# A change to a kernel

A Trainium2 kernel in raw Bass. Each change is traced through the code before it is run; then its result is given, and at the end why.

## The inputs

From the reference program:

~~~python
D_MODEL = 2048
BATCH = 1
SEQ = 256
DEPTH = 1
HEAD_DIM = 128
N_HEADS = D_MODEL // HEAD_DIM
N_FOX_HEADS = N_HEADS // 2
N_NSA_HEADS = N_HEADS - N_FOX_HEADS
NSA_GROUP = 4
NSA_KV_HEADS = N_NSA_HEADS // NSA_GROUP
D_MIX = (N_FOX_HEADS + N_NSA_HEADS) * HEAD_DIM
CMP_BLOCK = 32
CMP_STRIDE = 16
SLC_BLOCK = 64
SLC_TOPK = 16
WINDOW = 512
Q_BLOCK = 128
D_FF = -(-8 * D_MODEL // (3 * 256)) * 256
RMS_EPS = 1e-6
NEG_INF = -1e30
FORCE_SCORE = 1e9
FOX_W = N_FOX_HEADS * HEAD_DIM
NSA_W = N_NSA_HEADS * HEAD_DIM
KV_W = NSA_KV_HEADS * HEAD_DIM
IN_SPLITS = (FOX_W, FOX_W, FOX_W, N_FOX_HEADS, NSA_W, KV_W, KV_W, KV_W, KV_W, KV_W, KV_W, 3 * N_NSA_HEADS)
IN_WIDTH = sum(IN_SPLITS)
N_ATTN_HEADS = 8
ATTN_WIDTH = N_ATTN_HEADS * HEAD_DIM
N_CONV_GROUPS = 8
CONV_CH = N_CONV_GROUPS * HEAD_DIM
MIX_WIDTH = ATTN_WIDTH + CONV_CH
IN_COLS = 3 * ATTN_WIDTH + 2 * CONV_CH
CONV_K = 31
MOBA_BLOCK = 256
MOBA_TOPK = 3
Q_CHUNK = 128
N_MOD = 6
LN_EPS = 1e-5
NEG_INF_2 = -1e30
def setup_inputs(seed=0):
    out = dict(first_inputs(seed))
    for name, value in second_inputs(seed + 1).items():
        if name != "x":
            out[name + "_2"] = value
    return out
def setup_inputs(seed=0):
    import zlib
    import numpy as np
    out = dict(_drawn_inputs(seed))
    spreads = {}
    factors = {'attn_norm': 4.545,
     'fox_q_norm': 8.0,
     'fox_k_norm': 8.0,
     'nsa_q_norm': 8.0,
     'cmp_k_norm': 8.0,
     'slc_k_norm': 8.0,
     'win_k_norm': 8.0,
     'cmp_pos_k': 28.553,
     'cmp_pos_v': 7.786,
     'ffn_norm': 3.858,
     'mix_pre_g_2': 8.0,
     'mix_post_g_2': 181.127,
     'conv_b_2': 57.04,
     'conv_ln_g_2': 171.843,
     'conv_ln_b_2': 179.377,
     'ffn_pre_g_2': 182.105,
     'ffn_post_g_2': 200.0}
    for name, (base, spread) in spreads.items():
        noise = np.random.default_rng([zlib.crc32(name.encode()), seed]).standard_normal(out[name].shape)
        drawn = base * np.exp(spread * noise) if base else spread * noise
        out[name] = __import__('jax').numpy.asarray(drawn.astype(out[name].dtype))
    for name, factor in factors.items():
        out[name] = (out[name] * factor).astype(out[name].dtype)
    return out
~~~

## The kernel

This version passes the check below. Parts that the changes do not touch are left out, as marked.

~~~python
def build_two_blocks(nc, io, out):
    import concourse.bass as bass
    from concourse import mybir
    from contextlib import ExitStack
    F32, F32R = mybir.dt.float32, mybir.dt.float32r
    ACT = mybir.ActivationFunctionType
    ALU = mybir.AluOpType
    AX = mybir.AxisListType
    P = 128
    T, D = io["x"].shape[1], io["x"].shape[2]
    TT = T // P
    KD = D // P
# ... lines 13 to 17 left out
    CW = 512
    HPC = CW // HD
    KPU = 2
    NU = KD // KPU
    RAW_SLOTS, SPLIT_SLOTS = 4, 4
    SCALE = HD ** -0.5
    CMP_STRIDE, CMP_BLOCK = 16, io["cmp_pos_k"].shape[1]
    N_CMP = T // CMP_STRIDE - 1
    CONV_K, CONV_CH = io["conv_w_2"].shape[1], io["conv_w_2"].shape[2]
    CONV_G = CONV_CH // P
    BIG = 1e30
    TAB = T + P
    def wview(name):
        return io[name][0].rearrange("(k p) n -> p k n", p=P)
    W = {n: wview(n) for n in ("w_in", "w_out", "w_gate", "w_up", "w_down",
                               "w_in_2", "w_out_2", "w_gate_2", "w_up_2", "w_down_2", "ada_w_2")}
    def at(base, r, stride):
        return base if r is None else r * stride + base
    pos = {"C": 0, "U": 0, "R": 0, "A": 0}
    pending = []
    def chunk(w, n0, st, prev=None, k0=0, nu=NU, n_step=0, ada=None, **more):
        c = dict(w=w, n0=n0, n_step=n_step, st=st, prev=prev, k0=k0, nu=nu, C=pos["C"], U=pos["U"],
                 R=pos["R"], ada=None, keep=pending.pop() if pending else None, **more)
        if ada is not None and ada["half"] == 1:
            pending.append(dict(kind=ada["kind"], dst=ada["dst"], blk=ada["blk"]))
        if ada is not None:
            c["ada"] = dict(ada, A=pos["A"])
            pos["A"] += 4
        pos["C"] += 1
        pos["U"] += nu
        pos["R"] += nu
        return c
    o_ff = 3 * FOX_H * HD
    o_qn = o_ff + FOX_H
    o_kv = o_qn + NSA_H * HD
    o_gt = o_kv + 6 * NSA_G * HD
    N_SMALL = FOX_H + 3 * NSA_H
    IN1 = [(0, ("normed", "fq", 0)), (CW, ("normed", "fq", 4)), (2 * CW, ("normed", "fk", 0)),
           (3 * CW, ("normed", "fk", 4)), (4 * CW, ("value", "fv", 0)),
           (o_qn, ("normed", "nq", 0)), (o_qn + CW, ("normed", "nq", 4)), (o_kv, ("plain", "kcvc", 0)),
           (o_kv + CW, ("kv", "ks", 0)), (o_kv + 2 * CW, ("kv", "kw", 0)),
           (5 * CW, ("value", "fv", 4))]
    S_IN1 = []
    prev = None
    for n0, cons in IN1:
        S_IN1.append(chunk("w_in", n0, "act", prev))
        prev = cons
    LAST1 = prev
    SMALL_OUT = 5
    assert IN1[SMALL_OUT - 1][1][0] == "value"
    R_CMP = pos["R"]
    N_CMPU = 2 * 4
    ADA_AT = (1, 2, 5, 6)
    ADA_LATE = (4, 5, 6, 7)
    EARLY = 3
    pos["R"] += N_CMPU
    U_CMP = pos["U"]
    ada_blk = [0]
    def ada_pair(kind, col, dst, step=0, n=1):
        b = ada_blk[0]
        ada_blk[0] += n
        return [dict(kind=kind, col=col, dst=dst, blk=b, half=h, step=step) for h in range(2)]
    def out_pairs(w, dst, prev, ada, first):
        got = []
        for p in range(2):
            a = ada[p] or [None, None]
            for h in range(2):
                n = 2 * p + h
                got.append(chunk(w, n * CW, "mid", prev, ada=a[h], first=first if n == 0 else None))
                prev = ("add", dst, n, *(("sum", 1) if dst == "x" else ("gated_copy", 3)))
        return got, prev
    S_OUT1, prev = out_pairs("w_out", "x", None,
                             [ada_pair("row", 4 * CW * 2, 0), ada_pair("row", 4 * CW * 2 + CW, CW)], "mix1")
    LAST_OUT1 = prev
    KEEP_OUT1 = pending.pop()
    def ffn(tag, dst, ada_list, f):
        steps, prev, pair0 = [], None, f * (FF // CW)
        groups = [4, 4, 3]
        assert sum(groups) * CW == FF
        done = 0
        al = list(ada_list)
# ... lines 99 to 105 stand in the diff
                    assert all(blocks[q + 1][1] - blocks[q][1] == st and blocks[q + 1][0] == blocks[q][0]
                               for q in range(trips - 1))
                    a = ada_pair(blocks[0][0], blocks[0][1], blocks[0][2], st, trips)
                col = (done + j) * CW
                q = pair0 + done + j
                a1 = chunk("w_gate" + tag, col, "act", prev, n_step=CW, ada=a[0])
                a2 = chunk("w_up" + tag, col, "act", ("gate", q), n_step=CW, ada=a[1])
                if trips > 1:
                    for k, m in (("C", 2), ("U", 2 * NU), ("R", 2 * NU)):
                        pos[k] += m * (trips - 1)
                    if a[0]:
                        pos["A"] += 8 * (trips - 1)
                        pending[0]["blk"] += trips - 1
                        pending[0]["dst"] += (trips - 1) * (4 if a[0]["kind"] == "col" else CW)
                    else:
                        assert a1["keep"] is None
                return [a1, a2], ("up", q, 4 * j)
            body, nxt = pair(0, 1, prev)
            steps += body
# ... lines 125 to 131 stand in the diff
                    body, _ = pair(j, trips, nxt)
                    steps.append(dict(loop=trips, body=body))
                else:
                    body, _ = pair(j, 1, nxt)
                    steps += body
                j += trips
                nxt = ("up", pair0 + done + j - 1, 4 * (j - 1))
            prev = nxt
            kc = 4 * n
            for p in range(2):
                a = [None, None]
                if al:
                    k_, c_, d_ = al.pop(0)
                    a = ada_pair(k_, c_, d_)
                for h in range(2):
                    m = 2 * p + h
                    steps.append(chunk("w_down" + tag, m * CW, "mid", prev, k0=4 * done, nu=kc // KPU, ada=a[h],
                                       pairs=pair0 + done + n, first="ffn" if m == 0 else None))
                    how = ("copy" if dst == "y" and g == 0 else "part", None)
                    if g == len(groups) - 1:
                        how = ("sum", 2) if dst == "x" else ("gated_sum", 5)
                    prev = ("add", dst, m, *how)
            done += n
# ... lines 155 to 161 stand in the diff
           (0, ("plain", "mq", 0)), (CW, ("plain", "mq", 4)), (2 * CW, ("plain", "mk", 0)),
           (3 * CW, ("plain", "mk", 4)), (4 * CW, ("value", "mv", 0)), (5 * CW, ("value", "mv", 4))]
    S_IN2 = []
    prev = None
    CONV_POOL = [1, 2, 3]
    CONV_DVE = [g for g in range(CONV_G) if g not in CONV_POOL]
    CONV_A, CONV_B = 3, 5
    CONV_CUT = 128
    early = [(k, g) for k in range(CONV_K) for g in CONV_DVE + CONV_POOL[-1:] if g < 4]
    late = [(k, g) for k in range(CONV_K) for g in CONV_DVE if g >= 4]
    for i, (n0, cons) in enumerate(IN2):
        cv = []
        if CONV_A <= i < CONV_B:
            per = -(-len(early) // (CONV_B - CONV_A))
            cv = early[(i - CONV_A) * per:(i - CONV_A + 1) * per]
        if i >= CONV_B:
            per = -(-len(late) // (len(IN2) - CONV_B))
            cv = late[(i - CONV_B) * per:(i - CONV_B + 1) * per]
# ... lines 180 to 188 stand in the diff
    TURNS = [c for _, c in IN1 if c[0] != "value"] + [c for _, c in IN2 if c[0] not in ("value", "keep_a")]
    NORMED = [c for _, c in IN1 if c[0] in ("normed", "kv")]
    consumer_of = {}
    def note(steps, last):
        for s in steps:
            for trip in range(s.get("loop", 1)):
                for c in s.get("body", [s]):
                    p = c["prev"]
                    C = c["C"] + 2 * trip
                    if p:
                        consumer_of[C - 1] = (p[0], p[1] + trip) if p[0] in ("gate", "up") else p
        consumer_of[C] = last
    note(S_IN1, LAST1)
    note(S_OUT1, LAST_OUT1)
    note(S_FFN1, LAST_FFN1)
    note(S_IN2, LAST2)
    note(S_OUT2, LAST_OUT2)
    note(S_FFN2, LAST_FFN2)
    READ, n_free = {}, [0, 0]
    for C in range(len(consumer_of)):
        p = consumer_of[C]
        if p[0] in ("gate", "up", "glu"):
            READ[C] = (p[0], 2 * p[1] + 2)
        else:
            n_free[C % 2] += 1
            READ[C] = (("free", C % 2), n_free[C % 2])
    JOBS = []
    for h in range(FOX_H):
        JOBS.append(dict(q="fq", k="fk", v="fv", h=h, kv=h, o=h, chunk=h, first=True, last=True, gate=None,
                         table="mask", decay=True, cmp=False))
    for h in range(NSA_H):
        for b, (k, vv) in enumerate((("ks", "vs"), ("kw", "vw"))):
            JOBS.append(dict(q="nq", k=k, v=vv, h=h, kv=h // HPG, o=FOX_H + h, chunk=FOX_H + h, first=b == 0,
                             last=b == 1, gate=3 * h + 1 + b, table="alibi", decay=False, cmp=b == 1))
    N_JOB1, N_OUT_1 = len(JOBS), FOX_H + NSA_H
    for h in range(8):
        JOBS.append(dict(q="mq", k="mk", v="mv", h=h, kv=h, o=N_OUT_1 + h, chunk=h, first=True, last=True,
                         gate=None, table="mask2", decay=False, cmp=False))
    top = ExitStack()
    with top:
        def sb(name, shape, dt=F32, scope=None, side=None):
            kw = {"side": side} if side else {}
            return (scope or top).enter_context(nc.sbuf_tensor(name, shape, dt, **kw))
        def sem(name):
            return top.enter_context(nc.semaphore(name))
        x_res = sb("x_res", [P, TT, D])
        mid_hi = sb("mid_hi", [P, KD, T], F32R)
        mid_lo = sb("mid_lo", [P, KD, T], F32R)
        raw = sb("raw", [P, RAW_SLOTS, KPU, CW])
        w_hi = sb("w_hi", [P, SPLIT_SLOTS, KPU, CW], F32R)
        w_lo = sb("w_lo", [P, SPLIT_SLOTS, KPU, CW], F32R)
        ysb = sb("ysb", [P, TT, CW])
        zsb = sb("zsb", [P, TT, CW])
        ident = sb("ident", [P, P])
        ones = sb("ones", [P, P])
        consts = sb("consts", [P, 4])
        cols = sb("cols", [P, P])
        pos_cols = sb("pos_cols", [P, 2 * CMP_BLOCK])
        conv_w_cols = sb("conv_w_cols", [P, CONV_G, CONV_K + 1])
        q_gain = sb("q_gain", [P, 2])
        norm_scale = sb("norm_scale", [P, 4, KD])
        norm_shift = sb("norm_shift", [P, 4, KD])
        mod_cols = sb("mod_cols", [P, 4 * KD])
        c_act = sb("c_act", [P, KD])
        sq_sum = sb("sq_sum", [P, 6, TT, D // CW])
        mean_sq = sb("mean_sq", [P, 6, TT])
        std = sb("std", [P, 6, TT])
        rstd = sb("rstd", [P, 6, TT])
        head_ss = sb("head_ss", [P, TT * HPC])
        head_std = sb("head_std", [P, TT * HPC])
        head_rstd = sb("head_rstd", [P, TT * HPC])
        ada_bias = sb("ada_bias", [P, CW])
        right = ExitStack()
        act_hi = sb("act_hi", [P, KD, T], F32R, right, "right")
        act_lo = sb("act_lo", [P, KD, T], F32R, right, "right")
        right.close()
        right = ExitStack()
# ... lines 266 to 321 left out
        gate_row1 = sb("gate_row1", [P, D], F32, B)
# ... lines 323 to 338 left out
        y_acc = sb("y_acc", [P, TT, D], F32, Ds)
        gate_row2 = sb("gate_row2", [P, D], F32, Ds)
# ... lines 341 to 356 left out
        ss_act, ms_ready, std_ready, rstd_ready = (sem("ss_act"), sem("ms_ready"), sem("std_ready"),
                                                   sem("rstd_ready"))
# ... lines 359 to 370 left out
        ada_bias_loaded, ada_used, ada_summed, ada_out = (sem("ada_bias_loaded"), sem("ada_used"),
                                                          sem("ada_summed"), sem("ada_out"))
# ... lines 373 to 392 left out
        def wait_read(eng, C, r=None):
            key, value = READ[C]
            eng.wait_ge(READ_SEM[key], at(value, r, 2))
# ... lines 396 to 407 left out
        def keep(eng, prev, t, put, done):
# ... lines 409 to 416 left out
            elif kind == "plain" and prev[1] == "kcvc":
                put(heads["kc"][:, :, cols_t], v(0, 2), 1.0)
                put(heads["vc"][:, :, cols_t], v(2, 4), 1.0).then_inc(done, 1)
            elif kind == "plain":
# ... lines 421 to 427 left out
        def squares(i):
            return i * TT * (D // CW) - (D // CW if i else 0)
# ... lines 430 to 438 left out
        def _(sp):
# ... lines 440 to 470 left out
            def load(c, r):
                for u in range(c["nu"]):
# ... lines 473 to 483 left out
                    ada_at = ADA_LATE if c is S_OUT2[0] else ADA_AT
# ... lines 485 to 488 left out
            run(S_IN1, sp, load)
# ... lines 490 to 502 left out
            def load_out1(c, r):
                if c is c0:
# ... lines 505 to 520 left out
            run(S_FFN1, sp, load)
            run(S_IN2, sp, load)
            run(S_OUT2, sp, load)
# ... lines 524 to 526 left out
            run(S_FFN2, sp, load)
            for t in range(TT):
                for h in range(2):
                    sp.wait_ge(x_updated, 4 * (TT + t) + 2 * h + 2)
                    sp.dma_start(out[0, t * P:(t + 1) * P, h * D // 2:(h + 1) * D // 2],
                                 x_res[:, t, h * D // 2:(h + 1) * D // 2]).then_inc(out_stored, 16)
            sp.wait_ge(out_stored, 16 * 2 * TT)
        @block.gpsimd
        def _(pool):
# ... lines 536 to 574 left out
            for blk in (blk_k, blk_v):
                pads = blk[:, :, :].rearrange("p l (g n) -> p l g n", g=NSA_G)[:, :, :, N_CMP:]
# ... lines 577 to 601 left out
        def _(pe):
# ... lines 603 to 651 left out
            def consume(prev, C, r):
                if prev is None or prev[0] in ("value", "keep_a", "add", "gate"):
# ... lines 654 to 677 left out
            def gemm(c, r, before=lambda u: None, after=lambda u: None):
# ... lines 679 to 681 left out
                for u in range(nu):
# ... lines 683 to 687 left out
                    if c.get("first") == "mix2" and u < NU - CONV_G // KPU:
                        pe.wait_ge(o_lo, N_OUT_1 + KPU * (u + 1))
                    if c.get("first") == "mix2" and u >= NU - CONV_G // KPU:
                        pe.wait_ge(ln_lo, 1 if u < NU - CONV_G // KPU // 2 else 2)
                    if c.get("first") == "ffn":
# ... lines 693 to 709 left out
                    if c is S_IN1[SMALL_OUT] and u == 6:
                        small_fold()
                    if c is S_IN1[SMALL_OUT + 2] and u == 3:
# ... lines 713 to 719 left out
                    if a and a["half"] == 1 and u == 5:
                        pe.wait_ge(ada_used, at(2 * (a["A"] + 4), r, 16))
                        if a["blk"] >= 1:
                            pe.wait_ge(ada_out, at(a["blk"], r, 1))
# ... lines 724 to 741 left out
                            pe.matmul(s[:, c0:c0 + n], decay[:, t * P:(t + 1) * P],
                                      minus_eye[:, h:h + 1].to_broadcast([FOX_H, n]), start=False, stop=False)
                            ins = pe.matmul(s[:, c0:c0 + n], ident[0:FOX_H, h:h + 1].to_broadcast([FOX_H, P]),
                                            decay[:, 0:n], start=False, stop=True)
                    ins.then_inc(scored, 1)
                def turn(j):
                    pe.wait_ge(scaled, 2 * j + 2)
                    if j - j0 >= 2:
                        pe.wait_ge(p_out, j - 1)
                    for c in range(3):
                        ins = pe.transpose(bank[2 + j % 2][:, c * P:(c + 1) * P], prob[:, j % 2, c * P:(c + 1) * P],
                                           ident[:, :])
                    ins.then_inc(p_turned, 1)
                def values(j):
                    b = JOBS[j]
                    o = bank[4 + b["o"] % 2]
                    pe.wait_ge(p_out, j + 1)
                    if b["first"] and j > j0 and b["o"] - JOBS[j0]["o"] >= 2:
                        pe.wait_ge(o_lo, b["o"] - 1)
                    v = vals[b["v"]]
                    pT = probT[:, j % 2, :]
                    pe.matmul(o[:, 0:T], v[:, 0, b["kv"], :], pT[:, 0:T], start=b["first"], stop=False)
                    ins = pe.matmul(o[:, P:T], v[:, 1, b["kv"], :], pT[:, T:TAB], start=False, stop=b["last"] and not b["cmp"])
                    if b["cmp"]:
                        pe.wait_ge(cmp_pT_out, 1)
                        r0 = 32 * (b["h"] % 4)
                        ins = pe.matmul(o[:, 0:T], vcmp[r0:r0 + 32, b["kv"], :],
                                        cmp_probT[r0:r0 + 32, b["h"] // 4, :], start=False, stop=True)
                    ins.then_inc(pv_done, 1)
                for i in range(j0, j1 + 3):
                    if i < j1:
                        scores(i)
                    if j0 + 2 <= i < j1 + 2:
                        turn(i - 2)
                    if i >= j0 + 3:
                        values(i - 3)
                    hook(i)
            first_gemm(S_IN1[0], 0)
            run(S_IN1[1:], pe, gemm)
            consume(LAST1, C_IN1, None)
            wait_read(pe, C_IN1 - 2)
            wait_read(pe, C_IN1 - 1)
            pe.wait_ge(decay_ready, 1)
            pe.wait_ge(turn_out_a, len(IN1) - 2)
            pe.wait_ge(turn_out_d, len(IN1) - 2)
            def compressed(i):
                if i in (-1, 0):
                    kind, blk = i + 1, (blk_k, blk_v)[i + 1]
                    pe.wait_ge(blk_zero, kind + 1)
                    pe.wait_ge(blk_ready, kind + 1)
                    for j in range(4):
                        R = R_CMP + 4 * kind + j
                        pe.wait_ge(raw_loaded[R % RAW_SLOTS], 16 * (R // RAW_SLOTS + 1))
                        w = raw[:, R % RAW_SLOTS].rearrange("p a n -> p (a n)")
                        for l in range(8):
                            ins = pe.matmul(MISC[kind][0:64, 0:HD], blk[:, 8 * j + l, :], w[:, l * HD:(l + 1) * HD],
                                            start=(j + l == 0), stop=(j == 3 and l == 7))
                        ins.then_inc(cmp_used, 1)
                if i == 1:
                    pe.wait_ge(kc_n, 1)
                    pe.transpose(MISC[0][:, T:T + 64], kcn[:, :], ident[0:64, 0:64]).then_inc(kc_turned, 1)
                if i == 3:
                    pe.wait_ge(kc_ready, 1)
                    pe.wait_ge(vc_ready, 1)
                    for h in range(NSA_H):
                        for t in range(TT):
                            g = h // HPG
                            c0 = (t * NSA_H + h) * 32
                            ins = pe.matmul(MISC[1][:, c0:c0 + 32], heads["nq"][:, h, t * P:(t + 1) * P],
                                            kcmpT[:, 32 * g:32 * g + 32], start=True, stop=True)
                    ins.then_inc(cmp_scored, 1)
                if i == 8:
                    pe.wait_ge(cmp_p, 1)
                    for hh in range(2):
                        for t in range(TT):
                            src = cmp_prob[:, t * NSA_H + hh * 4:t * NSA_H + hh * 4 + 4, :].rearrange(
                                "p h n -> p (h n)")
                            ins = pe.transpose(MISC[0][:, (hh * TT + t) * P:(hh * TT + t + 1) * P], src, ident[:, :])
# ... lines 820 to 835 stand in the diff
                if i == N_JOB1 + 2:
                    pe.wait_ge(conv_pool, 1)
                    pe.wait_ge(conv_dve, len(early) + len(late))
                    for g in range(CONV_G):
                        ins = pe.matmul(MISC[0][:, 0:T], ones[:, :], convT[:, g, :], start=(g == 0),
                                        stop=(g == CONV_G - 1))
                    ins.then_inc(ln_sum, 1)
                if i == N_JOB1 + 5:
                    pe.wait_ge(ln_sq, 1)
                    for g in range(CONV_G):
                        ins = pe.matmul(MISC[1][:, 0:T], ones[:, :], conv_sq[:, g, :], start=(g == 0),
                                        stop=(g == CONV_G - 1))
                    ins.then_inc(ln_var, 1)
            attend(N_JOB1, len(JOBS), cost2, prob2, probT2, layer_norm)
            run(S_OUT2, pe, gemm)
            first_gemm(S_FFN2[0], 3)
            run(S_FFN2[1:], pe, gemm)
        @block.scalar
        def _(act):
            chain = [0]
            def link(ins):
                chain[0] += 1
                ins.then_inc(chain_a, 1)
                act.wait_ge(chain_a, chain[0])
            n_sq = [0]
            def square(i, t, q, src):
                act.activation(ysb[:, 0, :], src, ACT.Square, accum_out=sq_sum[:, i, t, q:q + 1]).then_inc(ss_act, 1)
                n_sq[0] += 1
                act.wait_ge(ss_act, n_sq[0])
            def root_table():
                link(act.activation(head_std[:, 0:1], consts[:, 2:3], ACT.Sqrt))
            def root(i):
                act.wait_ge(ms_ready, i + 1)
                act.activation(std[:, i, :], mean_sq[:, i, :], ACT.Sqrt, bias=consts[:, 0:1],
                               scale=1.0 / D).then_inc(std_ready, 1)
            def rows(i, i_stat):
                j = i % NU
                act.wait_ge(rstd_ready, i_stat + 1)
                if i >= 2:
                    act.wait_ge(xn_turned, i - 1)
                act.activation(ysb[:, i % 2, 0:KPU * P], x_res[:, 0, j * KPU * P:(j + 1) * KPU * P], ACT.Copy,
                               scale=rstd[:, i_stat, 0:1]).then_inc(xn_ready_a, 1)
            def first_split(c, n, i_stat):
                def norm_hi(j):
                    i = n * NU + j
                    act.wait_ge(full_ready, i + 1)
                    act.activation(act_hi[:, KPU * j:KPU * j + KPU, :].rearrange("p k t -> p (k t)"),
                                   zsb[:, i % 2, :], ACT.Copy).then_inc(act_hi_done, 1)
                def before(u):
                    if u + 1 < NU:
                        rows(n * NU + u + 1, i_stat)
                    if u >= 1:
                        norm_hi(u - 1)
                    if n == 0 and u == 1:
                        act.wait_ge(small_loaded, 32)
                        act.activation(ws[:, :, 0, :], w_small[:, :, :], ACT.Copy).then_inc(ws_split_hi, 1)
                rows(n * NU, i_stat)
                split(c, None, before)
                norm_hi(NU - 1)
            def pre(prev, C, r):
                if prev is None:
                    return
                A_, free = acc(C - 1), acc_free[(C - 1) % 2]
                kind = prev[0]
                if kind == "gate":
                    q = prev[1]
                    if q >= 1:
                        act.wait_ge(h_ready, at(2 * q, r, 2))
                    for t in range(TT):
                        ins = act.activation(ysb[:, t, :], A_[t][:, :], ACT.Silu).then_inc(sig_ready, 1)
                elif kind == "add" and prev[4] is not None:
                    _, dst, n, how, i = prev
                    for t in range(TT):
                        if how == "gated_copy":
                            square(i, t, n, A_[t][:, :])
                        else:
                            wait_read(act, C - 1)
                            d = x_res if dst == "x" else y_acc
                            square(i, t, n, d[:, t, n * CW:(n + 1) * CW])
                elif kind == "value":
# ... lines 916 to 920 left out
                elif kind == "keep_a":
# ... lines 922 to 927 left out
                elif kind == "glu":
                    for t in range(TT):
                        act.activation(zsb[:, t, :], A_[t][:, :], ACT.Sigmoid).then_inc(glu_sig, 1)
                elif kind == "plain":
# ... lines 932 to 938 left out
                elif kind in ("normed", "kv"):
# ... lines 940 to 952 left out
            def post(prev, C, r):
                if prev is None or prev[0] in ("value", "keep_a", "add", "gate"):
# ... lines 955 to 967 left out
            def split(c, r, before=lambda u: None, units=None):
                for u in units or range(c["nu"]):
# ... lines 970 to 976 left out
                    if u == 3:
                        pre(c["prev"], c["C"], r)
                    if c is S_IN1[SMALL_OUT] and u == 6:
                        act.wait_ge(cols_ready, 2)
                        act.activation(c_act[:, :], cols[:, 64:64 + KD], ACT.Silu).then_inc(c_ready, 1)
                    if c is S_IN1[SMALL_OUT + 1] and u == 6:
# ... lines 983 to 1016 left out
            for q in range(D // CW):
                square(0, 0, q, x_res[:, 0, q * CW:(q + 1) * CW])
            root(0)
            first_split(S_IN1[0], 0, 0)
            run(S_IN1[1:], act, split)
            act.wait_ge(parts_used, LAST_U["in1"])
            pre(LAST1, C_IN1, None)
            post(LAST1, C_IN1, None)
# ... lines 1025 to 1043 left out
            pre(LAST_OUT1, LAST_C["out1"], None)
            root(1)
            first_split(S_FFN1[0], 1, 1)
            run(S_FFN1[1:], act, split)
            root_table()
            pre(LAST_FFN1, LAST_C["ffn1"], None)
            root(2)
            first_split(S_IN2[0], 2, 2)
            run(S_IN2[1:], act, split)
            act.wait_ge(parts_used, LAST_U["in2"])
            pre(LAST2, LAST_C["in2"], None)
            post(LAST2, LAST_C["in2"], None)
            def layer_norm(i):
# ... lines 1057 to 1063 left out
                early_split(S_OUT2[0], i, len(JOBS))
# ... lines 1065 to 1076 left out
            split(S_OUT2[0], None, before=conv_hi, units=range(EARLY, NU))
            run(S_OUT2[1:], act, split)
            root_table()
            act.wait_ge(parts_used, LAST_U["out2"])
            pre(LAST_OUT2, LAST_C["out2"], None)
            root(3)
            for t in range(TT):
                for q in range(D // CW):
# ... lines 1085 to 1087 left out
            first_split(S_FFN2[0], 3, 4)
            run(S_FFN2[1:], act, split)
            root_table()
            pre(LAST_FFN2, LAST_C["ffn2"], None)
            root(5)
        @block.vector
        def _(dve):
# ... lines 1095 to 1144 left out
            def pre(prev, C, r):
                if prev is None:
# ... lines 1147 to 1157 left out
                if kind == "add":
# ... lines 1159 to 1161 left out
                    for t in range(TT):
# ... lines 1163 to 1166 left out
                        elif how == "copy":
# ... lines 1168 to 1193 left out
                elif kind == "glu":
# ... lines 1195 to 1199 left out
            def post(prev, C, r):
                if prev is None or prev[0] in ("value", "keep_a", "add", "gate"):
# ... lines 1202 to 1230 left out
            def ada_step(c, r, i):
# ... lines 1232 to 1234 left out
                for kk in range(KPU):
# ... lines 1236 to 1238 left out
                    if k == 0:
                        if a["blk"] >= 1:
                            dve.wait_ge(ada_summed, at(a["blk"], r, 1))
                        dve.wait_ge(ada_bias_loaded, at(16 * (a["blk"] + 1), r, 16))
# ... lines 1243 to 1247 left out
            def ada_keep(a, r):
                dve.wait_ge(ada_summed, at(a["blk"] + 1, r, 1))
                if a["kind"] == "col":
                    j0 = a["dst"]
                    dve.tensor_copy(mod_cols[:, bass.ds(at(j0, r, 4), 4)], MISC[0][:, 0:4]).then_inc(ada_out, 1)
                else:
                    row = gate_row1 if a["kind"] == "row" else gate_row2
                    o = row[:, bass.ds(at(a["dst"], r, CW), CW)]
                    dve.tensor_tensor(o, MISC[0][:, :], o, ALU.mult).then_inc(ada_out, 1)
            def split(c, r, before=lambda u: None, after=lambda u: None, units=None):
                nu = c["nu"]
                conv = list(c.get("conv", []))
                for u in units or range(nu):
# ... lines 1261 to 1270 left out
                    for _ in range(-(-len(conv) // (nu - u))):
                        conv_step(*conv.pop(0))
                    ada_at = ADA_LATE if c in (S_OUT1[0], S_OUT2[0]) else ADA_AT
                    if c["ada"] and u in ada_at:
                        ada_step(c, r, ada_at.index(u))
                    if u == 2 and c is S_OUT1[2]:
# ... lines 1277 to 1279 left out
                    if c is S_IN1[SMALL_OUT + 1] and u == 3:
# ... lines 1281 to 1283 left out
                    if u == 3:
                        pre(c["prev"], c["C"], r)
                    if c is S_IN1[SMALL_OUT] and u == 3:
# ... lines 1287 to 1289 left out
                    if c is S_IN1[SMALL_OUT + 1] and u == 3:
# ... lines 1291 to 1295 left out
                    if c is S_IN1[SMALL_OUT + 2] and u == 1:
# ... lines 1297 to 1302 left out
                    if c is S_IN1[SMALL_OUT + 2] and u == 6:
# ... lines 1304 to 1313 left out
            def attend(j0, j1, cost, prob, row_min, row_sum, row_inv, hook=lambda i: None):
                for i in range(j0, j1 + 4):
# ... lines 1316 to 1326 left out
                    if j0 < i <= j1:
# ... lines 1328 to 1331 left out
                        if b["gate"] is not None:
# ... lines 1333 to 1343 left out
            def gated_add(i_stat, base):
                for t in range(TT):
                    for q in range(D // CW):
                        cols_q = slice(q * CW, (q + 1) * CW)
                        dve.scalar_tensor_tensor(x_res[:, t, cols_q], y_acc[:, t, cols_q], rstd[:, i_stat, t:t + 1],
                                                 x_res[:, t, cols_q], ALU.mult, ALU.add).then_inc(x_updated, 1)
                dve.wait_ge(x_updated, base + TT * (D // CW))
            dve.wait_ge(x_loaded[1], 16)
            for q in range(D // CW):
                x_q = x_res[:, 1, q * CW:(q + 1) * CW]
                link(dve.tensor_tensor_reduce(zsb[:, 1, :], x_q, x_q, 1.0, 0.0, ALU.mult, ALU.add,
                                              sq_sum[:, 0, 1, q:q + 1]))
            mean_root(0)
            rows(0, 0)
            dve.wait_ge(cols_turned, 1)
            dve.tensor_copy(cols[:, 0:110], MISC[0][:, 0:110]).then_inc(cols_ready, 1)
            dve.tensor_copy(pos_cols[:, :], MISC[0][:, 128:192])
            dve.tensor_copy(conv_w_cols[:, :, 0:CONV_K],
                            MISC[1][:, 0:32 * CONV_G].rearrange("p (g k) -> p g k", k=32)[:, :, 0:CONV_K]).then_inc(
                cols_ready, 1)
            dve.wait_ge(cols_ready, 2)
            dve.tensor_scalar(q_gain[:, 0:1], cols[:, 80:81], -SCALE, None, ALU.mult)
            dve.tensor_scalar(q_gain[:, 1:2], cols[:, 82:83], -SCALE, None, ALU.mult)
            link(dve.tensor_copy(norm_scale[:, 0:2, :].rearrange("p n k -> p (n k)"), cols[:, 0:2 * KD]))
            dve.wait_ge(tables_made, 1)
            first_split(S_IN1[0], 0, 0)
            run(S_IN1[1:], dve, split)
            dve.wait_ge(parts_used, U_CMP)
            dve.wait_ge(gates_ready, 1)
            def compressed(i):
                if i in (-2, -1):
                    kind, blk, src = ((0, blk_k, "kc"), (1, blk_v, "vc"))[i + 2]
                    for g in range(NSA_G):
                        for j in range(2):
                            tok = heads[src][:, g, CMP_STRIDE * j:CMP_STRIDE * (j + N_CMP)].rearrange(
                                "p (n l) -> p l n", l=CMP_STRIDE)
                            pc = pos_cols[:, kind * CMP_BLOCK + 16 * j:kind * CMP_BLOCK + 16 * j + 16]
                            ins = dve.tensor_tensor(blk[:, 16 * j:16 * j + 16, 32 * g:32 * g + N_CMP], tok,
                                                    pc.unsqueeze(2).to_broadcast([P, 16, N_CMP]), ALU.add)
                    ins.then_inc(blk_ready, 1)
                early_split(S_OUT1[0], i, N_JOB1)
                if i == 0:
                    dve.wait_ge(kc_std, 1)
                    link(dve.reciprocal(kc_ss[:, 2:3], kc_ss[:, 1:2]))
                    dve.tensor_scalar(kcn[:, :], MISC[0][0:64, 0:HD], kc_ss[:, 2:3], None, ALU.mult).then_inc(kc_n, 1)
                if i == 2:
                    dve.wait_ge(cmp_used, 8)
                    dve.wait_ge(tables_made, 2)
                    for q in range(4):
                        for g in range(NSA_G):
                            ins = dve.tensor_copy(vcmp[32 * q:32 * q + 16, g, :], MISC[1][32 * g:32 * g + 16, 0:HD])
                    ins.then_inc(vc_ready, 1)
                    dve.wait_ge(kc_turned, 1)
                    dve.tensor_scalar(kcmpT[:, :], MISC[0][:, T:T + 64], cols[:, 83:84], None, ALU.mult).then_inc(
                        kc_ready, 1)
                if i == 4:
                    dve.wait_ge(cmp_scored, 1)
                    link(dve.tensor_tensor(cmp_cost[:, :, :].rearrange("p h n -> p (h n)"), MISC[1][:, :],
                                           cmp_tab[:, :, :, :].rearrange("p t h n -> p (t h n)"), ALU.add))
                    link(dve.tensor_reduce(cmp_min[:, :], cmp_cost[:, :, :], AX.X, ALU.min))
                    dve.tensor_tensor(cmp_cost[:, :, :], cmp_cost[:, :, :],
                                      cmp_min[:, :].unsqueeze(2).to_broadcast([P, TT * NSA_H, 32]),
                                      ALU.subtract).then_inc(cmp_shift, 1)
                if i == 6:
                    dve.wait_ge(cmp_exp, 1)
                    probs4 = cmp_prob[:, :, :].rearrange("p (t h) n -> p t h n", t=TT)
                    link(dve.tensor_tensor(probs4, probs4,
                                           cmp_ok[:, :, :].unsqueeze(2).to_broadcast([P, TT, NSA_H, 32]), ALU.mult))
                    link(dve.tensor_reduce(cmp_sum[:, :], cmp_prob[:, :, :], AX.X, ALU.add))
                    link(dve.tensor_scalar(cmp_sum[:, :], cmp_sum[:, :], 1e-30, None, ALU.max))
                    link(dve.reciprocal(cmp_min[:, :], cmp_sum[:, :]))
                    link(dve.tensor_tensor(cmp_min[:, :].rearrange("p (t h) -> p t h", t=TT),
                                           cmp_min[:, :].rearrange("p (t h) -> p t h", t=TT),
                                           gates[:, :, :].rearrange("p t (h b) -> p t h b", b=3)[:, :, :, 0], ALU.mult))
                    dve.tensor_tensor(cmp_prob[:, :, :], cmp_prob[:, :, :],
                                      cmp_min[:, :].unsqueeze(2).to_broadcast([P, TT * NSA_H, 32]),
                                      ALU.mult).then_inc(cmp_p, 1)
            compressed(-2)
            compressed(-1)
            attend(0, N_JOB1, cost1, prob1, row_min1, row_sum1, row_inv1, compressed)
            dve.wait_ge(c_ready, 1)
            split(S_OUT1[0], None, units=range(EARLY, NU))
# ... lines 1426 to 1434 stand in the diff
            first_split(S_FFN1[0], 1, 1)
            run(S_FFN1[1:], dve, split)
            last_add(LAST_FFN1, LAST_C["ffn1"], S_FFN1[-1]["U"] + S_FFN1[-1]["nu"], KEEP_FFN1)
            mean_root(2)
            dve.wait_ge(ada_out, 16)
            for i in range(2):
                sh, sc = 2 * i * KD, (2 * i + 1) * KD
                dve.tensor_copy(norm_shift[:, 2 + i, :], mod_cols[:, sh:sh + KD])
                link(dve.scalar_tensor_tensor(norm_scale[:, 2 + i, :], mod_cols[:, sc:sc + KD], 1.0,
                                              cols[:, (2 + i) * KD:(3 + i) * KD], ALU.add, ALU.mult))
            dve.wait_ge(uT_zero, 1)
            first_split(S_IN2[0], 2, 2)
            run(S_IN2[1:], dve, split)
            dve.wait_ge(parts_used, LAST_U["in2"])
            pre(LAST2, LAST_C["in2"], None)
            post(LAST2, LAST_C["in2"], None)
            def layer_norm(i):
                if i == N_JOB1 + 3:
                    dve.wait_ge(ln_sum, 1)
                    link(dve.tensor_scalar(conv_mu[:, :], MISC[0][:, 0:T], 1.0 / CONV_CH, None, ALU.mult))
                    dve.tensor_tensor(convT[:, :, :], convT[:, :, :],
                                      conv_mu[:, :].unsqueeze(1).to_broadcast([P, CONV_G, T]),
                                      ALU.subtract).then_inc(ln_d, 1)
                early_split(S_OUT2[0], i, len(JOBS))
                if i == len(JOBS) + 1:
                    dve.wait_ge(ln_std, 1)
                    dve.reciprocal(conv_rs[:, :], conv_rs[:, :]).then_inc(ln_d, 1)
                if i == len(JOBS) + 3:
                    dve.wait_ge(ln_d, 2)
                    for half in range(2):
                        part = convT[:, half * CONV_G // 2:(half + 1) * CONV_G // 2, :]
                        dve.tensor_tensor(part, part, conv_rs[:, :].unsqueeze(1).to_broadcast([P, CONV_G // 2, T]),
                                          ALU.mult).then_inc(ln_y, 1)
            def conv_lo(u):
                if u in (EARLY + 1, EARLY + 3):
                    half = (u - EARLY) // 2
                    k0, k1 = half * CONV_G // 2, (half + 1) * CONV_G // 2
                    dve.wait_ge(ln_hi, half + 1)
                    dve.tensor_tensor(mid_lo[:, CONV_G + k0:CONV_G + k1, :], convT[:, k0:k1, :],
                                      mid_hi[:, CONV_G + k0:CONV_G + k1, :].bitcast(F32), ALU.subtract).then_inc(
                        ln_lo, 1)
# ... lines 1476 to 1482 stand in the diff
            dve.wait_ge(gate_loaded, 32)
            first_split(S_FFN2[0], 3, 4)
            run(S_FFN2[1:], dve, split)
            last_add(LAST_FFN2, LAST_C["ffn2"], S_FFN2[-1]["U"] + S_FFN2[-1]["nu"])
            mean_root(5)
            dve.wait_ge(y_gated, TT * (D // CW))
            gated_add(5, TT * (D // CW))
INPUTS = ["x", "attn_norm", "w_in", "fox_forget_bias", "fox_q_norm", "fox_k_norm", "nsa_q_norm", "cmp_k_norm",
          "slc_k_norm", "win_k_norm", "cmp_pos_k", "cmp_pos_v", "cmp_w_k", "cmp_w_v", "w_out", "ffn_norm",
          "w_gate", "w_up", "w_down", "c_2", "ada_w_2", "ada_b_2", "mix_pre_g_2", "mix_post_g_2", "w_in_2",
          "conv_w_2", "conv_b_2", "conv_ln_g_2", "conv_ln_b_2", "w_out_2", "ffn_pre_g_2", "ffn_post_g_2",
          "w_gate_2", "w_up_2", "w_down_2"]
def kernel(**inputs):
    import numpy as np
    import concourse.bacc as bacc
    from concourse import mybir
    from concourse.bass_utils import run_bass_kernel_spmd
    nc = bacc.Bacc("TRN2", target_bir_lowering=False, num_devices=1)
    arrays, io = {}, {}
    for name in INPUTS:
        a = np.ascontiguousarray(inputs[name])
        arrays[f"in_{name}"] = a
        io[name] = nc.dram_tensor(f"in_{name}", a.shape, mybir.dt.from_np(a.dtype), kind="ExternalInput").ap()
    shape = inputs["x"].shape
    out = nc.dram_tensor("out_x", shape, mybir.dt.float32, kind="ExternalOutput").ap()
    build_two_blocks(nc, io, out)
    r = run_bass_kernel_spmd(nc, [arrays], core_ids=[0])
    return r.results[0]["out_x"]
~~~

## The check

Each version is built for the chip and then run in the instruction-level simulator with its race detector on. The run must end, and the outputs must be finite and agree with the reference within bounds. A version can fail by a data race, a semaphore race, a deadlock, NaN or inf, wrong values, a read of memory that it has not written, or a refusal by the build. The simulator fills memory that was never written with NaN and refuses most reads of bytes that still belong to an earlier tile.

## Change 1, to the kernel above

~~~diff
--- before.py
+++ after.py
@@ -99,7 +99,9 @@
         for g, n in enumerate(groups):
             def pair(j, trips, prev):
                 a = [None, None]
-                if al:
+                if al and al[0] is None:
+                    al.pop(0)
+                elif al:
                     blocks = [al.pop(0) for _ in range(min(trips, len(al)))]
                     assert len(blocks) == trips
                     st = blocks[1][1] - blocks[0][1] if trips > 1 else 0
@@ -125,7 +127,7 @@
             j = 1
             while j < n:
                 trips = 1
-                while j + trips < n and (not al or (len(al) > trips and al[trips][0] == al[0][0]
+                while j + trips < n and (not al or pending and (len(al) > trips and al[trips][0] == al[0][0]
                                          and al[trips][1] - al[trips - 1][1] == CW)):
                     trips += 1
                 if trips > 1:
@@ -155,7 +157,7 @@
         return steps, prev
     col_blocks = [("col", part * D + q * CW, (i * 4 + q) * 4) for i, part in enumerate((0, 1, 3, 4))
                   for q in range(4)]
-    S_FFN1, LAST_FFN1 = ffn("", "x", col_blocks + [("row", 2 * D + 2 * CW, 2 * CW)], 0)
+    S_FFN1, LAST_FFN1 = ffn("", "x", [None] + col_blocks, 0)
     KEEP_FFN1 = pending.pop()
     IN2 = [(3 * 1024, ("keep_a", 0)), (4 * 1024, ("glu", 0)), (3 * 1024 + CW, ("keep_a", 1)),
            (4 * 1024 + CW, ("glu", 1)),
@@ -180,9 +182,10 @@
         S_IN2.append(chunk("w_in_2", n0, "act", prev, conv=cv))
         prev = cons
     LAST2 = prev
-    S_OUT2, LAST_OUT2 = out_pairs("w_out_2", "y", None, [ada_pair("row", 2 * D + 3 * CW, 3 * CW), None], "mix2")
-    S_FFN2, LAST_FFN2 = ffn("_2", "y", [("row2", 5 * D + q * CW, q * CW) for q in range(4)], 1)
-    C_IN1, C_IN2 = len(S_IN1), S_IN2[0]["C"]
+    S_OUT2, LAST_OUT2 = out_pairs("w_out_2", "y", None, [ada_pair("row", 2 * D + q * CW, q * CW) for q in (2, 3)], "mix2")
+    KEEP_OUT2 = pending.pop()
+    S_FFN2, LAST_FFN2 = ffn("_2", "y", [None] + [("row2", 5 * D + q * CW, q * CW) for q in range(4)], 1)
+    C_IN1 = len(S_IN1)
     LAST_C = {"in1": C_IN1, "out1": S_OUT1[-1]["C"] + 1, "ffn1": S_FFN1[-1]["C"] + 1,
               "in2": S_IN2[-1]["C"] + 1, "out2": S_OUT2[-1]["C"] + 1, "ffn2": S_FFN2[-1]["C"] + 1}
     LAST_U = {"in1": U_CMP, "out2": S_OUT2[-1]["U"] + NU, "in2": S_IN2[-1]["U"] + NU}
@@ -820,16 +823,14 @@
                     ins.then_inc(cmp_pT, 1)
             compressed(-1)
             attend(0, N_JOB1, cost1, prob1, probT1, compressed)
-            def flush_acc(C):
-                wait_read(pe, C - 2)
-                wait_read(pe, C - 1)
             run(S_OUT1, pe, gemm)
             first_gemm(S_FFN1[0], 1)
             run(S_FFN1[1:], pe, gemm)
             first_gemm(S_IN2[0], 2)
             run(S_IN2[1:], pe, gemm)
             consume(LAST2, LAST_C["in2"], None)
-            flush_acc(LAST_C["in2"])
+            wait_read(pe, LAST_C["in2"] - 2)
+            wait_read(pe, LAST_C["in2"] - 1)
             pe.wait_ge(turn_out_a, len(TURNS))
             pe.wait_ge(turn_out_d, len(TURNS))
             def layer_norm(i):
@@ -1426,9 +1427,9 @@
             run(S_OUT1[1:], dve, split)
             def last_add(prev, C, U, kept=None):
                 dve.wait_ge(parts_used, U)
-                pre(prev, C, None)
                 if kept:
                     ada_keep(kept, None)
+                pre(prev, C, None)
                 wait_read(dve, C - 1)
             last_add(LAST_OUT1, LAST_C["out1"], S_OUT1[-1]["U"] + NU, KEEP_OUT1)
             mean_root(1)
@@ -1476,7 +1477,7 @@
             attend(N_JOB1, len(JOBS), cost2, prob2, row_min2, row_sum2, row_inv2, layer_norm)
             split(S_OUT2[0], None, before=conv_lo, units=range(EARLY, NU))
             run(S_OUT2[1:], dve, split)
-            last_add(LAST_OUT2, LAST_C["out2"], LAST_U["out2"])
+            last_add(LAST_OUT2, LAST_C["out2"], LAST_U["out2"], KEEP_OUT2)
             mean_root(3)
             gated_add(3, 0)
             mean_root(4)
~~~

### Trace

1. Hunks, in order.
 - `pair`: a leading `None` in `al` gives a pair with no ada block.
 - Trip rule: a multi-trip loop with ada also needs `pending` non-empty.
 - FFN1 list: becomes `[None] + col_blocks`; the row block for columns 2*CW moves out.
 - OUT2: ada blocks q=2 and q=3 (`gate_row1`), then `KEEP_OUT2`. FFN2 gets `[None]` plus four row2 blocks. `C_IN2` goes.
 - PE: `flush_acc` is inlined as two `wait_read` calls.
 - `last_add`: `ada_keep` (MISC[0], `ada_out`) moves before `pre`. OUT2's call now passes `KEEP_OUT2`.

2. Block numbers. OUT1 makes blk 0 and 1. FFN1 makes 16 col blocks, blk 2..17. OUT2 makes 18 and 19. FFN2 makes 20..23. The total stays 24 (before: 2+17+1+4). `pos["A"]` rises by 8 per block and is 16 on entry to FFN1.

3. FFN1, group 0 (n=4). `pair(0,1,...)` pops `None`; `pending` is empty after `KEEP_OUT1`, so both chunks have `keep=None`. At j=1, `al` is non-empty and `pending` empty, so trips=1: col 0 as blk 2, with A from 16 to 24, and its half 1 fills `pending`. At j=2 the list starts at col 1 and its neighbour differs by CW, so trips=2. The body's `a1` pops the keep of blk 2, dst 0; trip r=1 keeps blk 3, dst 4. The new `pending` has blk 3, dst 4, raised by one trip to blk 4, dst 8. That matches the keep of trip 1's own block. The `pending` test is what gives trip 0 a keep to perform. The down chunks take cols 3 and 4.

4. Groups 1 and 2. Group 1: col 5 in pair 0; at j=1 cols 6 and 7 differ by CW, while 7 to 8 differs by 2D-3*CW = 2560, so trips=2; col 8 alone at j=3; down takes 9 and 10. Group 2: col 11; loop 12, 13; down 14, 15. All 16 are used, and `KEEP_FFN1` is a col keep, blk 17, dst 60. The equal-step assertion holds in each loop (512).

5. FFN2. Pair 0 has none, pair 1 has blk 20, the loop has 21 and 22, and the first down pair has 23, kept at the second down pair's first chunk. After that `al` and `pending` are empty, so the three- and two-trip loops meet `assert a1["keep"] is None`. `gated_sum` reads `gate_row2` only at g=2, long after.

6. Is `mod_cols` complete when norm_scale is formed? `dve.wait_ge(ada_out, 16)` no longer covers blk 17, which takes the count to 18. `last_add` now keeps blk 17 before `pre`, and then `wait_read(dve, C - 1)` waits for increments of DVE work issued after the keep. The Trainium skill gives DVE as a strict FIFO; a wait for a later operation therefore puts blk 17's write behind it. `mean_root(2)` stands between as well. For this read, the moved line does its job.

7. PE side. For blk b, `pe.wait_ge(ada_out, at(a["blk"], r, 1))` demands b keeps before the sum. For 19 that is 19 keeps; blk 18 is kept in OUT2 chunk 2, because `out_pairs` pops `pending` there, and half 1 of blk 19 is in chunk 3 at u=5. No cycle shows. `KEEP_OUT2` waits for `ada_summed` 20, which PE posts in chunk 3 before OUT2 ends.

8. The moved use of `gate_row1`. OUT2's results are consumed as `("add", "y", n, "gated_copy", 3)`. Result n=2 is consumed in chunk 3 at u=3, and its gate columns 1024..1535 (blk 18) are kept in chunk 2, a chunk earlier. Result n=3 is consumed by `last_add`, and needs columns 1536..2047, blk 19. Formerly blk 19 was computed in chunks 0 and 1 and kept in chunk 2, well before that read. Now it is kept by `KEEP_OUT2` itself.

9. The resulting DVE sequence is: `dve.wait_ge(parts_used, U)`; in `ada_keep`, `dve.wait_ge(ada_summed, ...)`; `dve.tensor_tensor(o, MISC[0][:, :], o, ALU.mult).then_inc(ada_out, 1)` writing `gate_row1[:, 1536:2048]`; then `pre(prev, C, None)`, whose gated copy for t=0 takes the gate of those columns. Question: does anything make DVE wait for that write? `ada_keep` ends with the increment, with no `link` and no `wait_ge(ada_out, ...)`. `last_add` adds none between the calls. Its `wait_read` comes after `pre`, too late.

10. Could another engine's semaphore carry the order? A wait in `pre` on ACT's squares would rest on `square(i, t, n, A_[t][:, :])`, issued by ACT after `act.wait_ge(parts_used, LAST_U["out2"])`; that chain does not contain the keep. The body of the gated copy and the lines at the head of `pre` are left out, so a wait on `ada_out` there cannot be excluded; the diff adds none, and the old order needed none. A fixed wait for the full count at n=0 would have stalled the old kernel, whose blk 19 was kept only in chunk 2.

11. Does same-engine order suffice for this read? The Trainium skill says the per-operation drain does not make a same-engine read-after-write safe: with no semaphore, the tail of a just-written tile was read stale. The kernel follows that elsewhere, as in `link(dve.reciprocal(kc_ss...))` before its reader, or `gated_add` ending in a wait on its own `x_updated`. Here no operation intervenes between writer and reader: t=0 is the next DVE operation on the printed path.

12. Other neighbours. In OUT1, the keep before `pre` writes `gate_row1` columns CW..2*CW while `pre` writes `x_res`; no overlap. FFN2's `last_add` has no `kept`. PE's two inlined `wait_read` calls keep the same C values, so that removal loses no wait. No printed line still uses `C_IN2`. No shape grows.

13. Weighing: block numbers, loop keeps, `mod_cols` and the PE waits close. The unguarded place is OUT2's `last_add`: DVE writes `gate_row1[:, 1536:2048]` and reads it in the next operation with no printed wait. The race detector should report it before values matter. The remaining doubt is the unprinted part of `pre`. The forecast is a data race.

Verdict before the run: it fails with a data race (chance of passing: 35 in 100).

### Result

The version failed with a data race.

~~~text
RaceCondition: Single-core race (core 0)
READ(gate_row1) without proper synchronization with prior op WRITE(gate_row1) which is DVE instruction #1578, but this READ is only synchronized with DVE instructions through #1577.
Prior Instruction I-20043 : DVE TensorTensor wait:S[ada_summed]>=20 out=[dt.float32@gate_row1_set+1536:[[2048, 128], [1, 512]]] in=[dt.float32@bank6_set:[[512, 128], [1, 512]], dt.float32@gate_row1_set+1536:[[2048, 128], [1, 512]]] op=AluOpType.mult  update:S[ada_out]++1
Current Instruction I-20045 : DVE TensorTensor wait:S[ss_act]>=27 out=[dt.float32@y_acc_set+1536:[[4096, 128], [1, 512]]] in=[dt.float32@bank0_set:[[512, 128], [1, 512]], dt.float32@gate_row1_set+1536:[[2048, 128], [1, 512]]] op=AluOpType.mult 
~~~

## Trying a fix

Steps 9 and 11 found it: DVE #1578 (I-20043, `ada_out` increment) writes `gate_row1+1536`; I-20045 reads it, waiting only for `ss_act` 27, with DVE covered through #1577. A wait inside `last_add` serves every `kept` block; for `KEEP_OUT2` it is 20.

~~~diff
--- before.py
+++ after.py
@@ -1430,4 +1430,5 @@
                 if kept:
                     ada_keep(kept, None)
+                    dve.wait_ge(ada_out, kept["blk"] + 1)
                 pre(prev, C, None)
                 wait_read(dve, C - 1)
~~~

Block numbers 1, 17 and 19 give waits for 2, 18 and 20, each reached by the keep just issued, so no deadlock follows. At 20 the write of `gate_row1` has completed before both gated copies. At 18 the wait also covers all of `mod_cols`. No space is added. The remaining risk is a fault in FFN2, whose loop over blocks 21 and 22 lies behind the reported race and was likely never reached. Chance of passing: 86 in 100.

The patched version passed the check.

The pass confirms that the missing wait was the whole fault this check met; the patched version was not run on a chip. It cures the fault and keeps the change. The wait also stands in OUT1's and FFN1's `last_add`, where `pre` adds into `x_res` and does not need it. The later `dve.wait_ge(ada_out, 16)` is by itself too low for all of `mod_cols`, which takes 18; in the patched version `last_add` already supplies that count.

## Why change 1 failed

A DVE read must be synchronised with the earlier DVE write; queue order is not enough. The rule comes from the race detector and from the Trainium skill.

Before the change, blk 19 was OUT2's only block and was kept in chunk 2, with the rest of that chunk and chunk 3 of DVE work and waits before the read; OUT2's `last_add` had no `kept`.

Chip harm is unclear: the skill's stale cases are a `[P,1]` scalar and a tile's tail, while this read streams the same 512 columns in the same order.

The trace in hindsight. The forecast of a data race was right, and steps 9 and 11 decided it. Step 10 had to leave open a wait in the left-out lines of `pre`; the message shows `ss_act` as the read's own wait, and DVE's synchronisation with itself ending at #1577, so no left-out wait covers the write.

Step 6 misstates the wait of 16 where it says that it "no longer covers blk 17". In the kernel before the change the column blocks were also 2 to 17, and 16 covered only blk 0 to 15. The step's reliance on `wait_read` rests on left-out increments; in the patched version the wait in `last_add` covers blk 17 directly.

To carry over. When a change moves a producer next to its consumer on the same DVE queue, check that an explicit drain stands between them, or a wait on the producer's own semaphore or on a count that is reached only after the producer has completed; a wait on any other count does not order the pair.
